# A change to a kernel

A Trainium2 kernel in raw Bass. Each change is traced through the code before it is run; then its result is given, and at the end why.

## The inputs

From the reference program:

~~~python
D_MODEL = 1024
BATCH = 1
SEQ = 1024
DEPTH = 1
GRID_W = 64
CTX_LEN = 256
MIX_DIM = D_MODEL
ATT_DIM = MIX_DIM // 2
CONV_DIM = MIX_DIM - ATT_DIM
HEAD_DIM = 64
N_HEADS = ATT_DIM // HEAD_DIM
NA_ROWS = 8
NA_COLS = 16
CONV_WIDTH = 31
D_FF = 4 * D_MODEL
IN_PROJ_DIM = 3 * ATT_DIM + 2 * CONV_DIM
N_MOD = 6
ROPE_BASE = 10000.0
EPS = 1e-6
MEM_LEN = 256
N_HEADS_MLA = 8
QK_NOPE_DIM = 64
QK_ROPE_DIM = 32
QK_HEAD_DIM = QK_NOPE_DIM + QK_ROPE_DIM
V_HEAD_DIM = 64
Q_LORA_RANK = 3 * D_MODEL // 8
KV_LORA_RANK = D_MODEL // 4
MLA_WIDTH = N_HEADS_MLA * V_HEAD_DIM
CONV_WIDTH_2 = D_MODEL // 2
CONV_K = 3
N_HEADS_MEM = 4
MEM_HEAD_DIM = 128
MEM_WIDTH = N_HEADS_MEM * MEM_HEAD_DIM
N_BRANCH = 3
Q_BLOCK = 128
IN_SIZES = (Q_LORA_RANK, KV_LORA_RANK, QK_ROPE_DIM,
            CONV_WIDTH_2, CONV_WIDTH_2, CONV_WIDTH_2,
            MEM_WIDTH,
            MLA_WIDTH, CONV_WIDTH_2, MEM_WIDTH,
            N_BRANCH * D_MODEL)
IN_WIDTH = sum(IN_SIZES)
def setup_inputs(seed=0):
    out = dict(first_inputs(seed))
    for name, value in second_inputs(seed + 1).items():
        if name != "x":
            out[name + "_2"] = value
    return out
def setup_inputs(seed=0):
    import zlib
    import numpy as np
    out = dict(_drawn_inputs(seed))
    spreads = {}
    factors = {'ctx': 2.682,
     'norm1_g': 8.0,
     'norm2_g': 5.147,
     'dw_bias': 8.0,
     'conv_ln_g': 8.0,
     'conv_ln_b': 8.0,
     'rpb': 6.693,
     'b_gate_2': 4.6,
     'q_norm_g_2': 8.0,
     'kv_norm_g_2': 7.921,
     'q_head_g_2': 8.0,
     'k_head_g_2': 8.0,
     'mem_norm_g_2': 8.0,
     'mem_q_g_2': 8.0,
     'mem_k_g_2': 8.0,
     'conv_b_2': 6.959}
    for name, (base, spread) in spreads.items():
        noise = np.random.default_rng([zlib.crc32(name.encode()), seed]).standard_normal(out[name].shape)
        drawn = base * np.exp(spread * noise) if base else spread * noise
        out[name] = __import__('jax').numpy.asarray(drawn.astype(out[name].dtype))
    for name, factor in factors.items():
        out[name] = (out[name] * factor).astype(out[name].dtype)
    return out
~~~

## The kernel

This version passes the check below. Parts that the changes do not touch are left out, as marked.

~~~python
import collections
import itertools
from contextlib import ExitStack
import numpy as np
import concourse.bass as bass
from concourse import mybir
F32 = mybir.dt.float32
F32R = mybir.dt.float32r
I32 = mybir.dt.int32
ALU = mybir.AluOpType
ACT = mybir.ActivationFunctionType
AX = mybir.AxisListType.X
P = 128
T = 1024
TT = T // P
# ... lines 16 to 18 left out
CTX = 256
# ... lines 20 to 23 left out
HD = 64
# ... lines 25 to 27 left out
Q_ROWS, Q_COLS = 8, 16
K_ROWS, K_COLS = 12, 32
WIN = K_ROWS * K_COLS
KEYS = CTX + WIN
NKT = KEYS // P
# ... lines 33 to 53 left out
N_UNITS = sum(n for _, n in STAGE_UNITS)
# ... lines 55 to 71 left out
SHARED = {tag: (kind, stages[:i]) for kind, stages in KINDS.items() for i, (tag, _) in enumerate(stages)}
COUNTS = {f"{tag}_{what}": 1 for tag, _ in KINDS["rms"] for what in ("root", "rs", "spread")} \
# ... lines 74 to 76 left out
def build(nc, x_t, ctx_t, mem_t, w_ada, w_ada_late, units, small, rope_c, rope_s, na_bias, positions, out, x_spill,
# ... lines 78 to 82 left out
    def fixed(name, shape, offset, dt=F32):
        return nc.alloc_sbuf_tensor_at(name, [P, *shape], dt, offset=base + offset)
    def place(name, shape, kib, dt=F32):
        return nc.alloc_sbuf_tensor_at(name, [P, *shape], dt, offset=arena + int(kib * 1024))
    KIB = 1024
# ... lines 88 to 90 left out
    tmp = fixed("tmp", [4, T], 24 * KIB)
# ... lines 92 to 110 left out
    ctx_sb = place("ctx_sb", [KD, CTX], 36)
    hc_hi = place("hc_hi", [KD, CTX], 44, F32R)
    hc_lo = place("hc_lo", [KD, CTX], 52, F32R)
# ... lines 114 to 117 left out
    k_ctx = place("k_ctx", [4, CTX], 17)
    v_ctx = place("v_ctx", [2, HALF], 21)
    v_out = place("v_out", [2, TT, P], 25)
    q_t = place("q_t", [4, TT, P], 44)
    q_rot = [place(f"q_rot{j}", [TT, P], at) for j, at in enumerate([165, 169, 173, 33])]
    sin1 = place("sin1", [T], 60)
    conv = place("conv", [4, T], 64)
# ... lines 125 to 130 stand in the diff
    na_prob_t = place("na_prob_t", [2, 2, NKT, P], 143)
    bias_t = [place("bias0", [2, KEYS], 37)] + [fixed(f"bias{n}", [2, KEYS], (19 + 5 * n) * KIB) for n in range(1, 4)]
    mixa_hi = place("mixa_hi", [4, T], 96, F32R)
    mixa_lo = place("mixa_lo", [4, T], 112, F32R)
# ... lines 135 to 179 left out
    mem_sb = place("mem_sb", [KD, CTX], 168)
    mem_sum = place("mem_sum", [2, CTX], 176)
    hm_hi = place("hm_hi", [KD, CTX], 128, F32R)
    hm_lo = place("hm_lo", [KD, CTX], 136, F32R)
    m_k = place("m_k", [MH, CTX], 160)
# ... lines 185 to 200 left out
    region = nc.alloc_psum_tensor("region", [P, 2, T], F32)
    aux = nc.alloc_psum_tensor("aux", [P, T], F32)
    pv = nc.alloc_psum_tensor("pv", [P, 2, HALF], F32)
    pv_flat = pv[:].rearrange("p a b -> p (a b)")
    sems = {}
    def sem(name):
        tag, _, what = name.partition("_")
        if tag in SHARED:
            name = f"{SHARED[tag][0]}_{what}"
        if name not in sems:
            sems[name] = nc.alloc_semaphore(name)
        return sems[name]
    def reach(e, name, value):
        tag, _, what = name.partition("_")
        if tag in SHARED:
            kind, before = SHARED[tag]
            value = value + sum(COUNTS.get(f"{t}_{what}", n) for t, n in before)
        e.wait_ge(sem(name), value)
    raw_loaded = [sem("raw_loaded_0"), sem("raw_loaded_1")]
    free = [sem("region_free_0"), sem("region_free_1")]
# ... lines 221 to 225 left out
        def next_use(self):
            self.use += 1
            return self.use - 1
        def add(self, name, n=1):
            self.count[name] = self.count.get(name, 0) + n
            return self.count[name]
    def wait_region(e, use):
        if use >= 2:
            e.wait_ge(free[use % 2], use // 2)
    def copy(e, dst, src, **kw):
        return e.activation(dst, src, ACT.Copy, **kw)
# ... lines 237 to 240 left out
    def project(pe, use, unit, xh, xl, nk, width=T, m=P, off=0, step=P, wait_k=None, half_done=None, beside=None):
# ... lines 242 to 244 left out
        for lo in range(0, width, HALF):
            n = min(HALF, width - lo)
            for k in range(nk):
                if wait_k is not None and lo == 0:
                    wait_k(k)
                if beside is not None and lo:
                    beside(k)
                w = slice(off + k * step, off + k * step + m)
                last = mm3(pe, region[0:m, r, lo:lo + n], w_hi[:, s, w], w_lo[:, s, w],
                           xh[:, k, lo:lo + n], xl[:, k, lo:lo + n], k == 0, k == nk - 1)
            if half_done is not None and lo == 0:
# ... lines 256 to 329 left out
    def meet(e, pos, engines=2):
# ... lines 331 to 334 left out
    def rms_act(e, ch, tag, src, nk, width, n, scale_from_ready=None, tmp=tmp, rs=3, root=True):
# ... lines 336 to 344 left out
    def root_act(e, tag, dst, src, n, eps):
        e.activation(dst, src, ACT.Sqrt, scale=1.0 / n, bias=eps).then_inc(sem(f"{tag}_root"), 1)
# ... lines 347 to 350 left out
    def rms_pe(e, tag, nk, width, tmp=tmp):
        column_sums(e, tag, lambda k: tmp[:, k % 2], nk, width)
    def rms_dve(e, ch, tag, width, tmp=tmp, rs=3):
        inverse_dve(e, tag, 1, tmp[:, rs, 0:width])
    def norm_act(e, ch, tag, nk, width, hi, scale, bias, func=ACT.Identity, tmp=tmp):
        for k in range(nk):
            t = tmp[:, k % 2, 0:width]
            reach(e, f"{tag}_nm", k + 1)
            e.activation(t, t, func, scale=scale(k), bias=bias(k) if bias else 0.0).then_inc(sem(f"{tag}_af"), 1)
            reach(e, f"{tag}_af", k + 1)
            copy(e, hi[:, k, 0:width], t).then_inc(sem(f"{tag}_hi"), 1)
    def norm_dve(e, ch, tag, nk, width, src, hi, lo, tmp=tmp, rs=None):
        def low(k):
            reach(e, f"{tag}_hi", k + 1)
            e.tensor_tensor(lo[:, k, 0:width], tmp[:, k % 2, 0:width], hi[:, k, 0:width].bitcast(F32),
# ... lines 366 to 375 left out
    def split_act(e, tag, k, dst, src):
        copy(e, dst, src).then_inc(sem(f"{tag}_hi"), 1)
# ... lines 378 to 380 left out
    def ada_pe(e, g):
# ... lines 382 to 384 left out
        for k in range(KD):
            quarter = slice(32 * (k % 4), 32 * (k % 4) + 32)
            last = e.matmul(pv[quarter, 0, 0:HALF], silu_wide[:, k], ada_buf[g][:, k], start=(k < 4), stop=(k >= 4))
            if k >= 4:
                last.then_inc(sem("ada_mm"), 1)
    def ada_turn_pe(e, g):
# ... lines 391 to 394 left out
        for m in range(4):
            last = e.matmul(pv[:, 1, 8 * g + 2 * m:8 * g + 2 * m + 2], ada_row[:, g % 2, m * P:(m + 1) * P], quad, start=True, stop=True)
        last.then_inc(sem("ada_tr"), 1)
    def ada_row_act(e, g):
# ... lines 399 to 401 left out
        copy(e, ada_row[:, g % 2], pv[:, 0, 0:HALF]).then_inc(sem("ada_row"), 1)
    def two_streams(first, n):
        return der[:, 0:96].rearrange("p (two c) -> p c two", two=2)[:, first:first + n]
    def ada_mod_dve(e, ch, g):
        reach(e, "ada_tr", g + 1)
        made = two_streams(0, 16).rearrange("p (s k) two -> p s k two", s=2)[:, :, 2 * g:2 * g + 2]
        turned = pv[:, 1, 8 * g:8 * g + 8].rearrange("p (s k two) -> p s k two", s=2, two=2)
# ... lines 409 to 412 left out
        ch(e.scalar_tensor_tensor(out=der[:, 64:80].rearrange("p (two k) -> p k two", two=2)[:, 2 * g:2 * g + 2],
                                  in0=two_streams(8 + 2 * g, 2), scalar=1.0, in1=gain, op0=ALU.add, op1=ALU.mult))
# ... lines 415 to 421 left out
    def first_norm_act(e, k):
        t = tmp[:, k % 2]
        reach(e, "n1_nm", k + 1)
        e.activation(t, t, ACT.Identity, scale=a1[:, k:k + 1], bias=mod_x[:, k:k + 1]).then_inc(sem("n1_af"), 1)
        reach(e, "n1_af", k + 1)
        copy(e, h_hi[:, k], t).then_inc(sem("n1_hi"), 1)
# ... lines 428 to 445 left out
    def first_pair_pe(e, pos):
        assert pos.use % 2 == 0 and UNIT0["u"] % 2 == 0
        def blocks(a, b):
            for k in range(a, b):
                reach(e, "n1_lo", k + 1)
                w = slice(k * P, k * P + P)
                for n in range(2):
                    if k == 0:
                        e.wait_ge(unit_split, UNIT0["u"] + n + 1)
                    for lo in (0, HALF):
                        last = mm3(e, region[:, n, lo:lo + HALF], w_hi[:, n, w], w_lo[:, n, w],
                                   h_hi[:, k, lo:lo + HALF], h_lo[:, k, lo:lo + HALF], k == 0, k == KD - 1)
# ... lines 458 to 486 left out
    def constants_dve(e, ch):
        ch(e.memset(eps_col, EPS))
        e.sem_inc(sem("eps"), 1)
        reach(e, "consts", 4)
        e.tensor_reduce(quad, ident[:].rearrange("p (q c) -> p c q", c=32)[:, 0:2], AX, ALU.add).then_inc(sem("quad"), 1)
        reach(e, "small_ld", 16)
        ch(e.tensor_scalar(qh_s, sp_("qh"), QK ** -0.5, None, ALU.mult))
# ... lines 494 to 499 stand in the diff
        reach(e, f"late_ld{n % 2}", 16 * (n // 2 + 1))
        for k in range(KD):
            quarter = slice(32 * (k % 4), 32 * (k % 4) + 32)
            last = e.matmul(late_out[quarter], silu_wide[:, k], w_raw[:, n % 2, k * P:(k + 1) * P], start=(k < 4), stop=(k >= 4))
            if k >= 4:
                last.then_inc(sem("late_used"), 1)
    def late_turn_pe(e, n):
        reach(e, "late_row", n + 1)
        return e.matmul(late_turned[:, 2 * n:2 * n + 2], late_row[:], quad, start=True, stop=True)
# ... lines 509 to 516 stand in the diff
        ch(e.tensor_tensor(mod_x[:, 16:16 + N_LATE], turned[:, :, 0], sp_("b_ada", N_LATE, 16), ALU.add))
        ch(e.scalar_tensor_tensor(out=a2, in0=mod_x[:, 32:40], scalar=1.0, in1=sp_("norm2", 8), op0=ALU.add, op1=ALU.mult))
    SWAP = [(i + 16) % 32 for i in range(32)]
    def proj1_pe(e, pos):
        first_pair_pe(e, pos)
        rms_pe(e, "rc", KD, CTX)
# ... lines 523 to 525 left out
        for j in range(4):
# ... lines 527 to 529 left out
            project(e, use, UNIT0["k"] + j, hc_hi, hc_lo, KD, width=CTX,
                    wait_k=(lambda k: reach(e, "nc_lo", k + 1)) if j == 0 else None).then_inc(unit_done, 1)
        def turn_v(j):
# ... lines 533 to 538 left out
            for t in range(2):
                last = e.transpose(pv[:, 0, t * P:(t + 1) * P], v_ctx_raw[:, j % 2, t * P:(t + 1) * P], ident[:])
            last.then_inc(sem("v_tr"), 1)
        for j in range(4):
# ... lines 543 to 545 left out
            project(e, use, UNIT0["v"] + j, hc_hi, hc_lo, KD, width=CTX).then_inc(unit_done, 1)
# ... lines 547 to 559 left out
    def by_tile(x, rb):
        return x.rearrange("p (b c) n -> p b c n", b=2)[:, rb].rearrange("p c (r n) -> p r c n", n=Q_COLS)
    def by_row(x, rb):
        return x[:, rb * HALF:(rb + 1) * HALF].rearrange("p (r c n) -> p r c n", c=4, n=Q_COLS)
    def proj1_act(e, pos, ch):
        def v_out_act(j):
# ... lines 566 to 568 left out
            copy(e, v_out[:, j % 2], aux[:].rearrange("p (t c) -> p t c", c=P)).then_inc(sem("v_turned"), 1)
            reach(e, "v_turned", j + 1)
            e.dma_start(v_spill[j].rearrange("(t p) c -> p t c", p=P), v_out[:, j % 2]).then_inc(sem(f"v_spill{j % 2}"), 16)
        for j in range(4):
            use = pos.next_use()
            reach(e, "k_part", j + 1)
            if j >= 2:
                reach(e, "rope_done", j - 1)
            copy(e, tmp[:, 2 + j % 2], region[:, use % 2]).then_inc(free[use % 2], 1)
            use = pos.next_use()
            e.wait_ge(unit_done, UNIT0["k"] + j + 1)
            copy(e, k_ctx[:, j], region[:, use % 2, 0:CTX]).then_inc(free[use % 2], 1)
        for j in range(4):
            use = pos.next_use()
            reach(e, "v_part", j + 1)
            if j < 2:
                reach(e, "rope_done", 3 + j)
            else:
                reach(e, "v_tr", j - 1)
            copy(e, tmp[:, 2 + j % 2], region[:, use % 2]).then_inc(free[use % 2], 1)
            e.wait_ge(free[use % 2], use // 2 + 1)
            e.sem_inc(sem("v_copied"), 1)
            use = pos.next_use()
            e.wait_ge(unit_done, UNIT0["v"] + j + 1)
            copy(e, v_ctx_raw[:, j % 2], region[:, use % 2, 0:CTX]).then_inc(free[use % 2], 1)
            e.wait_ge(free[use % 2], use // 2 + 1)
            e.sem_inc(sem("v_copied"), 1)
            if j:
                v_out_act(j - 1)
        for j in range(4):
            use = pos.next_use()
# ... lines 600 to 611 stand in the diff
        taps = iter(range(N_TAPS))
        def some_taps(n):
            for _ in range(n):
                conv_tap(e, ch, next(taps))
        e.memset(bias_t[0][:, :, 0:CTX], 0.0).then_inc(sem("bias_zero"), 1)
# ... lines 617 to 619 left out
        for j in range(4):
# ... lines 621 to 627 left out
            some_taps(10)
        reach(e, "rope1_ld", 32)
        for j in range(4):
# ... lines 631 to 634 left out
            ch(e.stream_shuffle(tmp[:, 0], src, SWAP))
            ch(e.tensor_tensor(tmp[:, 0], tmp[:, 0], sin1[:], ALU.mult))
            ch(e.tensor_tensor(k_rot[:, j], src, cos1[:], ALU.mult))
            e.tensor_tensor(k_rot[:, j], k_rot[:, j], tmp[:, 0], ALU.add).then_inc(sem("rope_done"), 1)
            reach(e, "rope_done", j + 1)
            some_taps(4)
        for j in range(4):
            pos.next_use(), pos.next_use()
# ... lines 643 to 651 stand in the diff
            ch(e.stream_shuffle(tmp[:, 0], src, SWAP))
            ch(e.tensor_tensor(tmp[:, 0], tmp[:, 0], sin1[:], ALU.mult))
            ch(e.tensor_tensor(src, src, cos1[:], ALU.mult))
            for rb in range(2):
                last = e.tensor_tensor(by_tile(q_rot[j], rb), by_row(src, rb), by_row(tmp[:, 0], rb), ALU.add)
                if rb:
                    last.then_inc(sem("rope_done"), 1)
# ... lines 659 to 664 stand in the diff
        e.tensor_copy(v_ctx[:, :, j * P:(j + 1) * P], pv[:, 0, 0:2 * P].rearrange("p (t c) -> p t c", c=P))\
            .then_inc(sem("v_ctx_turned"), 1)
    class Attention:
        def __init__(self, tag, heads, nkeys, bufs, score, v_of, store, bias=None, extra=None, beside_pe=None, beside_dve=None,
# ... lines 669 to 675 left out
        def s(self, what):
            return sem(f"{self.tag}_{what}")
        def pe(self, e, pos):
            uses = {}
            def scores(i):
                use = uses[i] = pos.next_use()
# ... lines 682 to 692 left out
            def values(i):
# ... lines 694 to 700 left out
                for b in range(self.nkt):
                    last = e.matmul(pv[:, i % 2, 0:P], self.prob_t[:, i % 2, b], self.v_of(i, b),
# ... lines 703 to 711 left out
        def act(self, e, pos, ch):
            def exps(i):
# ... lines 714 to 722 left out
                if not self.bias:
                    reach(e, self.tag + "_prob", i + 1)
                    e.sem_inc(free[use % 2], 1)
            def move(i):
# ... lines 727 to 729 left out
                copy(e, self.prob_t[:, i % 2, 0:self.split], aux[:, 0:self.split * P].rearrange("p (b k) -> p b k", k=P))\
# ... lines 731 to 738 left out
        def dve(self, e, pos, ch):
# ... lines 740 to 765 left out
            def store(i):
# ... lines 767 to 771 left out
                e.tensor_scalar(dst, pv[:, i % 2, cols], inv_sum[:, i % 4:i % 4 + 1], None, ALU.mult)\
# ... lines 773 to 781 left out
                    store(i - 3)
                if self.extra:
                    self.extra(e, ch, i)
            reach(e, self.tag + "_stored", self.n)
    NA_N = HEADS // 2 * TT
    def na_pe(e, pos):
        assert pos.use % 2 == 0
        def scores(i):
            j, q = divmod(i, TT)
            rb, cb = divmod(q, 4)
            if q == 0:
                reach(e, "q_t", 2 * j + 2)
                reach(e, "rope_done", 5 + j)
# ... lines 795 to 805 stand in the diff
                for s in range(2):
                    at = CTX + lo * K_COLS
                    last = e.matmul(region[:, s, at:at + n * K_COLS].rearrange("p (r c) -> p r c", c=K_COLS),
                                    q_rot[j][rows[s], q], keys[rows[s], lo:lo + n], start=True, stop=True)
                    if lo:
                        last.then_inc(sem("na_scored"), 1)
        def turn(i):
# ... lines 813 to 822 left out
            for s in range(2):
                last = e.transpose(pv[:, 1, s * P:(s + 1) * P], p[:, s, 4 * P:5 * P], ident[:])
            last.then_inc(sem("na_turned"), 1)
        def values(i):
            j, q = divmod(i, TT)
# ... lines 828 to 866 stand in the diff
            if i >= 2:
                reach(e, "na_summed", 2 * (i - 1))
            copy(e, na_prob_t[:, i % 2, s, 0:4], aux[:, s * HALF:(s + 1) * HALF].rearrange("p (b k) -> p b k", k=P))\
                .then_inc(sem("na_pt_act"), 1)
        def exps(i, s):
            c = 2 * (i % 4) + s
            reach(e, "na_most", 2 * i + s + 1)
            p = na_prob[:, i % 3, s]
            e.activation(p, p, ACT.Exp, scale=-1.0, bias=na_neg[:, c:c + 1], accum_out=na_sum[:, c:c + 1])\
                .then_inc(sem("na_exp"), 1)
        def norm(i):
            c, p = 2 * (i % 4) + 1, na_prob[:, i % 3, 1]
            reach(e, "na_inv", i + 1)
            e.activation(p, p, ACT.Copy, scale=na_inv[:, c:c + 1]).then_inc(sem("na_prob_act"), 1)
# ... lines 881 to 895 stand in the diff
        return dst[:, j].rearrange("p (r c) -> p r c", c=W_GRID)[:, 8 * rb:8 * rb + Q_ROWS, Q_COLS * cb:Q_COLS * cb + Q_COLS]
    N_BIAS = 3 * NA_N // 4
# ... lines 898 to 903 stand in the diff
            if i >= 3:
                reach(e, "na_turned", 3 * (i - 2))
            reach(e, "na_scored", 2 * i + s + 1)
            n = bias_of(i)
            if s == 0:
# ... lines 909 to 917 stand in the diff
            e.reciprocal(na_inv[:, c:c + 2], na_sum[:, c:c + 2]).then_inc(sem("na_inv"), 1)
            reach(e, "na_inv", i + 1)
            p = na_prob[:, i % 3, 0]
            e.tensor_scalar(p, p, na_inv[:, c:c + 1], None, ALU.mult).then_inc(sem("na_prob"), 1)
        def move(i):
            reach(e, "na_turned", 3 * i + 3)
            if i >= 2:
                reach(e, "na_summed", 2 * (i - 1))
            e.tensor_copy(na_prob_t[:, i % 2, :, 4], pv[:, 1, 0:2 * P].rearrange("p (s k) -> p s k", k=P))\
                .then_inc(sem("na_pt_dve"), 1)
# ... lines 928 to 953 stand in the diff
        pos.use += 2 * NA_N + 2
    def v_pair_load(e, j, cs):
        first = FIRST_COL[cs]
        for r in range(4):
            src = v_spill[j].rearrange("(g r c) f -> r c g f", r=4, c=W_GRID)[r, first:first + K_COLS]
            e.dma_start(v_pair[j % 2][r * K_COLS:(r + 1) * K_COLS, cs], src).then_inc(sem(f"v_pair_ld{j % 2}"), 16)
    def bias_load(e, n):
        if n >= 4:
            reach(e, "na_most", 2 * max(i for i in range(NA_N) if bias_of(i) == n - 4) + 2)
        e.dma_start(bias_t[n % 4][:, :, CTX:], na_bias[n]).then_inc(sem(f"bias_ld{n % 4}"), 16)
# ... lines 964 to 968 left out
    def conv_tap(e, ch, n):
        j, k = divmod(n, TAPS)
        src, w = glu[:, j, k:k + T], sp_("dww", 1, j * TAPS + k)
        if k == 0:
            ch(e.tensor_scalar(conv[:, j], src, w, sp_("dwb", 1, j), ALU.mult, ALU.add))
        else:
            ch(e.scalar_tensor_tensor(out=conv[:, j], in0=src, scalar=w, in1=conv[:, j], op0=ALU.mult, op1=ALU.add))
        if k == TAPS - 1:
            e.sem_inc(sem("conv_done"), 1)
    def conv_sum_pool(e):
        reach(e, "rope_done", 8)
# ... lines 980 to 984 left out
    def ln_mean_pe(e):
        reach(e, "conv_sum", 3)
        for lo in (0, HALF):
            last = e.matmul(region[:, 0, lo:lo + HALF], ones[:], conv_sum[:, lo:lo + HALF], start=True, stop=True)
# ... lines 989 to 999 left out
    def ln_deviation_dve(e, use, j):
# ... lines 1001 to 1004 left out
        if j == 3:
            reach(e, "ln_dev", 4)
            e.sem_inc(free[0], 1)
# ... lines 1008 to 1011 left out
    def ln_act(e, pos, ch):
# ... lines 1013 to 1015 left out
        reach(e, "na_lo", NA_N)
# ... lines 1017 to 1027 left out
    mix_hi, mix_lo = Joined(mixa_hi, mixc_hi), Joined(mixa_lo, mixc_lo)
    def out1_blocks(e, pos, n, a, b):
# ... lines 1030 to 1032 left out
        for k in range(a, b):
            if k >= 4 and n == 0:
                reach(e, "lnn_lo", k - 3)
            if k == 0:
                reach(e, "na_lo", NA_N)
            w = slice(k * P, k * P + P)
            for lo in (0, HALF):
                t = slice(lo, lo + HALF)
# ... lines 1041 to 1069 left out
    def r2_spread_pe(e, h):
        reach(e, "r2_rs", h + 1)
        for q in range(4):
            pick = ident[:, 32 * q:32 * q + 1].broadcast_to([P, P])
            last = e.matmul(pv[:, h, q * P:(q + 1) * P], pick, tmp[:, 3, h * P:(h + 1) * P], start=True, stop=True)
        last.then_inc(sem("r2_spread"), 1)
    def out1_dve(e, pos, ch):
        reach(e, "x_again", 16)
        for j in range(7):
# ... lines 1079 to 1088 left out
            for step in range(3 * j, min(3 * j + 3, 16)):
                angle_dve(e, ch, step)
        use = pos.next_use()
        def last(h):
# ... lines 1093 to 1099 left out
            if h:
                reach(e, "r2_half", 2)
                e.sem_inc(free[use % 2], 1)
# ... lines 1103 to 1111 left out
        for i in range(2 * KD):
# ... lines 1113 to 1118 left out
            e.tensor_tensor(n2_slots[:, i % 4], x1[:, k, t], pv[:, h], ALU.mult).then_inc(sem("n2_nm"), 1)
# ... lines 1120 to 1138 left out
    def out1_act(e, pos, ch):
# ... lines 1140 to 1161 left out
        def high(i):
            h, k = divmod(i, KD)
            reach(e, "n2_af", i + 1)
            copy(e, h2_hi[:, k, h * HALF:(h + 1) * HALF], n2_slots[:, i % 4]).then_inc(sem("n2_hi"), 1)
        for i in range(2 * KD):
            k, slot = i % KD, n2_slots[:, i % 4]
            reach(e, "n2_nm", i + 1)
            e.activation(slot, slot, ACT.Identity, scale=a2[:, k:k + 1], bias=mod_x[:, 24 + k:25 + k]).then_inc(sem("n2_af"), 1)
# ... lines 1170 to 1210 left out
    def mlp_pe(e, pos):
# ... lines 1212 to 1249 left out
        e.sem_inc(unit_done, SKIPPED_UNITS)
# ... lines 1251 to 1285 left out
    def mlp_act(e, pos, ch, high):
        u0 = UNIT0["mlp"]
        near, far = slice(0, HALF), slice(HALF, T)
        def first_square(f):
# ... lines 1290 to 1296 left out
            copy(e, ff_hi[:, f], buf).then_inc(sem("ff_hi"), 1)
        def unit_high(u):
            e.wait_ge(unit_done, u - 1)
            e.wait_ge(raw_loaded[u % 2], 16 * (u // 2 + 1))
            copy(e, w_hi[:, u % 2], w_raw[:, u % 2]).then_inc(sem("hi_split"), 1)
# ... lines 1302 to 1317 left out
        for _ in range(KD):
            pos.next_use()
        for g in range(1, MLP_GROUPS):
            for i in range(2):
                pair = mlp_pairs[2 * (g - 1) + i]
                def square(n, f, t, src=None):
# ... lines 1324 to 1330 left out
                    copy(e, ff_hi[:, f, t], b).then_inc(sem("ff_hi"), 1)
# ... lines 1332 to 1349 left out
        for d in range(KD):
            high(min(c + d + 5, c + KD))
            e.wait_ge(x1_added, 8 * (MLP_GROUPS - 2) + d + 1)
            e.activation(h2_hi[:, d], x1[:, d], ACT.Identity, scale=both_g[:, d:d + 1]).then_inc(sem("nu_hi"), 1)
# ... lines 1354 to 1358 left out
            e.activation(nf_sum[:, 1 if d else 3], x1[:, d], ACT.Square, scale=sp_("final", 1, d)).then_inc(sem("nf_sq"), 1)
# ... lines 1360 to 1375 left out
        for _ in range(FF_TILES):
# ... lines 1377 to 1444 left out
    def n3_act(e, pos):
        for k in range(KD):
            t = tmp[:, k % 2]
            reach(e, "n3_nm", k + 1)
            e.activation(t, t, ACT.Identity, scale=both_g[:, k:k + 1]).then_inc(sem("n3_af"), 1)
# ... lines 1450 to 1454 left out
            copy(e, h2_hi[:, k], t).then_inc(sem("n3_hi"), 1)
            if k in (2, 3):
                use = pos.next_use()
                e.wait_ge(unit_done, UNIT0["lat"] + k - 1)
                copy(e, q_lat[:, k - 2], region[:, use % 2]).then_inc(free[use % 2], 1)
    def n3_dve(e, pos):
# ... lines 1461 to 1463 left out
        def scale(i):
# ... lines 1465 to 1485 left out
    def nf_act(e, pos, ch):
# ... lines 1487 to 1489 left out
        e.activation(nf_b, nf_b, ACT.Sqrt, scale=1.0 / D).then_inc(sem("nf_root"), 1)
        e.activation(rs1[:], nf_a, ACT.Sqrt).then_inc(sem("rs1_root"), 1)
    RR = slice(NOPE, P)
# ... lines 1493 to 1538 left out
    def lat_act(e, pos, ch):
# ... lines 1540 to 1543 left out
        for i in range(LATS):
# ... lines 1545 to 1547 left out
            else:
                use = pos.next_use()
                e.wait_ge(unit_done, UNIT0["lat"] + i + 1)
                copy(e, dst, region[:, use % 2]).then_inc(free[use % 2], 1)
# ... lines 1552 to 1557 left out
        use = pos.next_use()
        e.wait_ge(unit_done, UNIT0["lat"] + LATS + 1)
        copy(e, k_pe[RR], region[RR, use % 2]).then_inc(free[use % 2], 1)
        norm_act(e, ch, "nk", NKVL, T, kvl_hi, lambda k: sp_("kvn", 1, k), None)
    def lat_dve(e, pos, ch):
# ... lines 1563 to 1565 left out
        e.sem_inc(sem("rs1_ready"), 1)
# ... lines 1567 to 1580 left out
    def k_turn_dve(e, ch, h):
        r, step = RR, h - 1
# ... lines 1583 to 1599 left out
    class Heads:
        def __init__(self, tag, heads, scale, wide=None):
# ... lines 1602 to 1612 left out
        def pe(self, e, pos, meanwhile=None):
# ... lines 1614 to 1654 left out
        def act(self, e, pos, ch):
# ... lines 1656 to 1669 left out
            for h, head in enumerate(self.heads):
# ... lines 1671 to 1680 left out
                copy(e, head.dst[0:head.made], region[0:head.made, use % 2, 0:head.width]).then_inc(free[use % 2], 1)
# ... lines 1682 to 1687 left out
        def dve(self, e, pos, ch, beside=None):
            tag = self.tag
            def finish(h):
# ... lines 1691 to 1697 left out
                e.sem_inc(sem(f"{tag}_sc"), 1)
            late = 2 if self.wide else 1
# ... lines 1700 to 1739 left out
    def uv_act(e, pos, ch):
        for g in range(4):
# ... lines 1742 to 1749 left out
            if g == 1:
                reach(e, "hd_sc", HEADS + 1)
                e.wait_ge(unit_done, UNIT0["uv"])
                copy(e, q_hi[:, 0], q_h[:, 0]).then_inc(sem("qk_hi"), 1)
                copy(e, k_hi[:, 0], k_h[:, 0]).then_inc(sem("qk_hi"), 1)
# ... lines 1755 to 1761 left out
    def mla_pe(e, pos):
        assert pos.use % 2 == 0
        uses = {}
# ... lines 1765 to 1802 left out
    def mla_act(e, pos, ch):
        def hi(h, full, high):
            if h >= 2:
                reach(e, "mla_scored", TT * (h - 1))
            copy(e, high[:, h % 2], full[:, h]).then_inc(sem("qk_hi"), 1)
# ... lines 1808 to 1834 left out
    def mla_dve(e, pos, ch):
# ... lines 1836 to 1845 left out
        def norm(i, s):
            m = 2 * i + s
            reach(e, "mla_exp", m + 1)
            e.sem_inc(free[s], 1)
# ... lines 1850 to 1894 left out
    def gate_act(e, pos, ch, tag, units):
        for j in range(4):
# ... lines 1897 to 1902 left out
            copy(e, o_hi[:, j], tmp[:, 2 + j % 2]).then_inc(sem(f"{tag}_hi"), 1)
    def gate_dve(e, pos, ch, tag, src=None):
# ... lines 1905 to 1913 left out
    def branch_pe(e, pos, b, lo_tag, beside=None):
# ... lines 1915 to 1926 left out
    def branch_act(e, pos, ch, b, behind=None):
# ... lines 1928 to 1939 left out
    def branch_dve(e, pos, ch, b, first=False, behind=None, ahead=None):
        u0 = UNIT0[f"br{b}"]
        for p in range(4):
# ... lines 1943 to 1945 left out
            for dd in range(2):
# ... lines 1947 to 1956 left out
                if first:
                    e.sem_inc(sem(f"br{b}_used"), 1)
# ... lines 1959 to 1988 left out
    def far_act(e, tag, sums_at, k):
        for n, (which, slot) in enumerate(FAR_ORDER):
            reach(e, f"{tag}_made", 3 * k + n + 1)
            copy(e, sums_at[0][which][:, k], far_f32[:, slot]).then_inc(sem(f"{tag}_hi"), 1)
    def last_sum_dve(e, ch, tag, sums_at, ks=range(4)):
# ... lines 1994 to 2006 left out
    def last_far_act(e, tag, units):
        e.wait_ge(unit_done, units)
        for k in range(4):
            reach(e, f"{tag}_made", 12 + k + 1)
            copy(e, h2_hi[:, k, HALF:], far_f32[:, k]).then_inc(sem(f"{tag}_hi"), 1)
# ... lines 2012 to 2047 left out
        def __init__(self, src, load, step, free_at, ends=None):
            self.src, self.load, self.step, self.free_at, self.ends = src, load, step, free_at, ends
    chunks = []
    def add_pair_chunks(pair, free_of, ends=(None, None)):
        a11, a12, a21, a22 = pair.blocks
        l11, l12, _, l22 = pair.loads
        s = 4 * pair.n
        for j, (src, load, step) in enumerate([(a11, l11, None), (a11, None, s + 3), (a21, None, s + 2), (pair.diff, None, s + 1),
                                               (a12, l12, None), (a11, None, s + 4), (a22, l22, None)]):
# ... lines 2057 to 2090 left out
    for g in range(1, MLP_GROUPS):
        for i in range(2):
            u, c, n = UNIT0["mlp"] + 8 * g + 2 * i, 22 * (g - 1) + 7 * i, 2 * (g - 1) + i
            s11, _, l11 = take(u, 0)
            s21, _, l21 = take(u + 1, 0)
            sd, freed, _ = take()
            s22, _, l22 = take(u + 1, 1)
            s12, _, l12 = take(u, 1)
# ... lines 2099 to 2104 left out
        for d in range(KD):
            c = tile_chunk(g) + d
            s, _, ld = take(UNIT0["mlp"] + 8 * g + 4 + d // 2, d % 2)
# ... lines 2108 to 2168 left out
        use = pos.next_use()
# ... lines 2170 to 2173 left out
        for lo in (0, HALF):
# ... lines 2175 to 2181 left out
    def highs_act(e):
        def high(upto):
            while high.next < min(upto, N_CHUNKS):
# ... lines 2185 to 2191 left out
                copy(e, w_hi[at], c.src).then_inc(sem("chunk_hi"), 1)
        high.next = 0
        return high
    def low_pool(e, c):
        reach(e, "chunk_hi", c + 1)
        e.tensor_tensor(w_lo[chunk_of(c)], chunks[c].src, w_hi[chunk_of(c)].bitcast(F32), ALU.subtract).then_inc(chunk_ready, 1)
        if chunks[c].ends is not None:
            e.wait_ge(chunk_ready, c + 1)
            e.sem_inc(unit_split, 1)
# ... lines 2201 to 2224 left out
    def mlp_chunks_pool(e):
# ... lines 2226 to 2235 left out
        e.sem_inc(unit_split, SKIPPED_UNITS)
        e.sem_inc(sem("hi_split"), SKIPPED_UNITS)
# ... lines 2238 to 2254 left out
    def pair_copy_act(e, pair):
# ... lines 2256 to 2258 left out
        copy(e, pair.work[0], pair.banks[0]).then_inc(first_copy, 1)
# ... lines 2260 to 2283 left out
    def cv_act(e, pos, high):
        for n in range(8):
# ... lines 2286 to 2297 left out
            if n % 2:
                reach(e, "cv_o", j + 1)
                copy(e, o_hi[:, j], z).then_inc(sem("cv_hi"), 1)
# ... lines 2301 to 2387 left out
    tmp_m = place("tmp_m", [4, CTX], 80)
    mem_heads = Heads("mh", [
        Head(UNIT0["mkq"] + h, 0, True, (h2_hi, h2_lo), KD, P, P, P, q_mem[:, h], scaled(mq_s)) for h in range(MH)
    ] + [
        Head(UNIT0["mkq"] + MH + h, 0, True, (hm_hi, hm_lo), KD, P, P, P, m_k[:, h], scaled(sp_("mk")),
             ready=(lambda e, k: reach(e, "nm_lo", k + 1)) if h == 0 else None, width=CTX) for h in range(MH)], mem_scale)
# ... lines 2394 to 2402 left out
    def mem_sums_pe(e):
        reach(e, "mem_sum", 2 * KD - 1)
        e.matmul(aux[:, 0:CTX], ones[:], mem_sum[:, 0], start=True, stop=True).then_inc(sem("mem_mm"), 1)
# ... lines 2406 to 2422 left out
    def mv_act(e, pos):
        for p in range(2):
            use = pos.next_use()
            e.wait_ge(unit_done, UNIT0["mv"] + 2 * p + 2)
            copy(e, m_v[:, :, 256 * p:256 * p + 256],
                 region[:, use % 2].rearrange("p (t c) -> p t c", c=HALF)[:, :, 0:256]).then_inc(free[use % 2], 1)
    def mem_score(e, i, dst):
        h, t = divmod(i, TT)
        return e.matmul(dst[:, 0:CTX], q_mem[:, h, t * P:(t + 1) * P], m_k[:, h], start=True, stop=True)
    mem_att = Attention("ma", MH, CTX, (prob, prob_t), mem_score, lambda i, b: m_v[:, b, P * (i // TT):P * (i // TT) + P],
# ... lines 2433 to 2441 left out
        ch(e.scalar_tensor_tensor(out=x3[:, j], in0=x3[:, j], scalar=sp_("final", 1, j), in1=rs1_again[:],
                                  op0=ALU.mult, op1=ALU.mult))
# ... lines 2444 to 2447 left out
    def out2_act(e, pos, ch):
# ... lines 2449 to 2453 left out
        for k in range(KD):
            reach(e, "br1_used", k + 1)
            copy(e, y_hi[:, k], y[:, k]).then_inc(sem("y_hi"), 1)
    def out2_dve(e, pos, ch):
# ... lines 2458 to 2461 left out
        for j in range(8):
            use = pos.next_use()
            if j < 7:
# ... lines 2465 to 2467 left out
                e.sem_inc(free[use % 2], 1)
# ... lines 2469 to 2478 left out
    with nc.Block() as block:
        @block.sync
        def _(sp):
# ... lines 2482 to 2496 left out
            def late_load(n):
                if n >= 2:
                    reach(sp, "late_used", 4 * (n - 1))
                else:
                    sp.wait_ge(unit_split, ATTN_SPLIT - 1 + n)
                sp.dma_start(w_raw[:, n % 2], w_ada_late[n]).then_inc(sem(f"late_ld{n % 2}"), 16)
            reach(sp, "bias_zero", 1)
            bias_load(sp, 0)
            reach(sp, "v_spill0", 32)
            reach(sp, "v_spill1", 32)
# ... lines 2507 to 2528 stand in the diff
            for s in range(2):
                sp.sem_inc(raw_loaded[s], 16 * SKIPPED_UNITS // 2)
                sp.wait_ge(chunk_ready, slot_free(s))
                load(UNIT0["lat"] + s, s)
# ... lines 2533 to 2561 left out
        def _(pool):
# ... lines 2563 to 2603 left out
        def _(act):
# ... lines 2605 to 2609 left out
            act.dma_start(sin1[:], rope_s).then_inc(sem("rope1_ld"), 16)
            act.dma_start(cos1[:], rope_c).then_inc(sem("rope1_ld"), 16)
# ... lines 2612 to 2621 left out
            rms_act(act, ch, "rc", lambda k: ctx_sb[:, k], KD, CTX, D, rs=2)
            u_act(act, pos, range(1))
            norm_act(act, ch, "nc", KD, CTX, hc_hi, lambda k: a1c[:, k:k + 1], lambda k: mod_c[:, k:k + 1])
# ... lines 2625 to 2646 left out
            root_act(act, "rm", tmp_m[:, 3], aux[:, 0:CTX], D, eps_col)
            norm_act(act, ch, "nm", KD, CTX, hm_hi, lambda k: sp_("memn", 1, k), None, tmp=tmp_m)
# ... lines 2649 to 2667 left out
        def _(dve):
# ... lines 2669 to 2710 left out
        def _(pe):
# ... lines 2712 to 2831 left out
    pos = np.stack([t // W_GRID, t % W_GRID]).astype(np.float32)
# ... lines 2833 to 2877 left out
~~~

## The check

Each version is built for the chip and then run in the instruction-level simulator with its race detector on. The run must end, and the outputs must be finite and agree with the reference within bounds. A version can fail by a data race, a semaphore race, a deadlock, NaN or inf, wrong values, a read of memory that it has not written, or a refusal by the build. The simulator fills memory that was never written with NaN and refuses most reads of bytes that still belong to an earlier tile. The race detector takes semaphore waits and drains, with what follows from them, as order. Queue order serves between TensorE's matmuls and transposes, except in the row-tile case below; on another engine it does not order a compute instruction's write after an earlier compute instruction's read, whatever the distance. It also counts as data races, when nothing orders them, two engines on one PSUM bank and 32-partition quadrant, reads included; two matmuls from different row tiles of one tiling mode into one bank and quadrant; and two Pool instructions in which different Q7 cores both read or both write the same 16 partitions, the cores being counted from each operand's start partition. A wait on an engine's compute instruction covers its earlier compute instructions. Most reads of SBUF or PSUM bytes last written under another tensor's name are refused, padding included.

## Change 1, to the kernel above

~~~diff
--- before.py
+++ after.py
@@ -125,6 +125,8 @@
     k_rot = place("k_rot", [4, T], 80)
     cos1 = place("cos1", [T], 160)
     late_row = place("late_row", [P], 178)
+    q3_raw = place("q3_raw", [T], 108)
+    q3_swapped = place("q3_swapped", [T], 124)
     v_ctx_raw = fixed("v_ctx_raw", [2, CTX], 28 * KIB)
     v_pair = [place("v_pair0", [4, 4, P], 25), place("v_pair1", [4, 4, P], 153)]
     na_prob = place("na_prob", [3, 2, KEYS], 128)
@@ -494,6 +496,7 @@
         ch(e.tensor_tensor(both_g, sp_("final", 8), sp_("norm_2", 8), ALU.mult))
         ch(e.tensor_scalar(mq_s, sp_("mq"), P ** -0.5, None, ALU.mult))
     N_LATE = 32
+    LATE_TWICE = 16
     late_out = region[:, 0, KEYS:KEYS + P]
     late_turned = region[:, 1, KEYS:KEYS + 2 * N_LATE]
     def late_pe(e, n):
@@ -509,8 +512,6 @@
     def late_act(e, n):
         reach(e, "late_used", 4 * (n + 1))
         copy(e, late_row[:], late_out).then_inc(sem("late_row"), 1)
-        reach(e, "late_row", n + 1)
-        e.sem_inc(free[0], 1)
     def late_end_dve(e, ch):
         reach(e, "late_tr", 1)
         turned = late_turned.rearrange("p (n two) -> p n two", two=2)
@@ -600,12 +601,13 @@
             e.wait_ge(unit_done, UNIT0["q"] + j + 1)
             if j < 2:
                 reach(e, "v_tr", 3 + j)
-            else:
-                reach(e, "rope_done", 3 + j)
+            elif j == 2:
+                reach(e, "rope_done", 5)
             for rb in range(2):
                 e.activation(by_tile(q_t[:, j], rb), by_row(region[:, use % 2], rb), ACT.Copy, scale=HD ** -0.5)\
                     .then_inc(sem("q_t"), 1)
-            e.activation(tmp[:, 2 + j % 2], region[:, use % 2], ACT.Copy, scale=HD ** -0.5).then_inc(free[use % 2], 1)
+            e.activation(q3_raw[:] if j == 3 else tmp[:, 2 + j % 2], region[:, use % 2], ACT.Copy, scale=HD ** -0.5)\
+                .then_inc(free[use % 2], 1)
             if j == 0:
                 v_out_act(3)
     def proj1_dve(e, pos, ch):
@@ -643,9 +645,13 @@
             if j:
                 v_ctx_dve(e, j - 1)
             some_taps(6)
-        for j in range(4):
+        some_taps(1)
+        for j in range(3):
             if j == 1:
                 v_ctx_dve(e, 3)
+                some_taps(3)
+            if j == 2:
+                some_taps(3)
             use = pos.next_use()
             e.wait_ge(free[use % 2], use // 2 + 1)
             src = tmp[:, 2 + j % 2]
@@ -659,6 +665,9 @@
                 else:
                     ch(last)
             reach(e, "rope_done", 5 + j)
+        for n in range(1, 4):
+            e.memset(bias_t[n][:, :, 0:CTX], 0.0).then_inc(sem("bias_zero"), 1)
+        some_taps(3)
         return taps
     def v_ctx_dve(e, j):
         reach(e, "v_tr", j + 1)
@@ -795,11 +804,11 @@
             uses = [pos.next_use(), pos.next_use()]
             keys = k_rot[:, j].rearrange("p (r c) -> p r c", c=W_GRID)[:, 4 * rb:4 * rb + K_ROWS, FIRST_COL[cb]:FIRST_COL[cb] + K_COLS]
             rows = [slice(0, 64), slice(64, 128)]
-            for s in range(2):
-                wait_region(e, uses[s])
-            late_pe(e, i)
             if i:
-                late_turn_pe(e, i - 1)
+                reach(e, "na_most", 2 * i)
+            else:
+                for s in range(2):
+                    wait_region(e, uses[s])
             for s in range(2):
                 e.matmul(region[:, s, 0:CTX], q_t[rows[s], j, q], k_ctx[rows[s], j], start=True, stop=True)
             for lo, n in ((0, 8), (8, 4)):
@@ -828,39 +837,48 @@
             rb, cb = divmod(q, 4)
             reach(e, "na_pt_act", 2 * i + 2)
             reach(e, "na_pt_dve", i + 1)
-            if i:
-                reach(e, "na_lo", i)
+            if i >= 2:
+                reach(e, "na_lo", i - 1)
             if q == 0:
                 reach(e, f"v_pair_ld{j % 2}", 256 * (j // 2 + 1))
             for b in range(NKT):
                 for s in range(2):
                     d = slice(64 * s, 64 * s + 64)
                     v = v_ctx[:, b, j * P + 64 * s:j * P + 64 * s + 64] if b < 2 else v_pair[j % 2][:, cb, rb + b - 2, d]
-                    last = e.matmul(pv[d, 0, 0:P], v, na_prob_t[:, i % 2, s, b], start=(b == 0), stop=(b == NKT - 1))
+                    last = e.matmul(pv[d, 0, i % 2 * P:(i % 2 + 1) * P], v, na_prob_t[:, i % 2, s, b], start=(b == 0), stop=(b == NKT - 1))
                     if b == NKT - 1:
                         last.then_inc(sem("na_summed"), 1)
         reach(e, "rope_done", 4)
         reach(e, "v_turned", 4)
         reach(e, "v_ctx_turned", 4)
+        def late(n):
+            if n:
+                late_turn_pe(e, n - 1)
+            late_pe(e, n)
         for i in range(NA_N + 3):
             if i < NA_N:
                 scores(i)
+                if i > LATE_TWICE:
+                    late(i)
+                elif i:
+                    late(i - 1)
             if 2 <= i < NA_N + 2:
                 turn(i - 2)
             if i == NA_N:
-                wait_region(e, pos.use + 1)
+                reach(e, "na_most", 2 * NA_N)
                 late_turn_pe(e, N_LATE - 1).then_inc(sem("late_tr"), 1)
             if i == NA_N + 1:
-                wait_region(e, pos.use)
                 ln_mean_pe(e)
             if i >= 3:
                 values(i - 3)
+            if i == LATE_TWICE:
+                late(i)
         pos.use += 2
     def na_act(e, pos, ch):
         def hi(i):
             j, q = divmod(i, TT)
             reach(e, "na_summed", 2 * i + 2)
-            copy(e, na_out(mixa_hi, j, q), pv[:, 0, 0:P].rearrange("p (r n) -> p r n", n=Q_COLS))\
+            copy(e, na_out(mixa_hi, j, q), pv[:, 0, i % 2 * P:(i % 2 + 1) * P].rearrange("p (r n) -> p r n", n=Q_COLS))\
                 .then_inc(sem("na_hi"), 1)
         def move(i, s):
             reach(e, "na_turned", 3 * i + 1 + s)
@@ -881,15 +899,19 @@
         for i in range(NA_N + 4):
             if i >= 4:
                 hi(i - 4)
+            if i == LATE_TWICE + 1:
+                late_act(e, LATE_TWICE)
             if 1 <= i < NA_N + 1:
                 norm(i - 1)
             for s in range(2):
                 if i < NA_N:
                     exps(i, s)
-                if s == 0 and i < NA_N:
-                    late_act(e, i)
                 if 2 <= i < NA_N + 2:
                     move(i - 2, s)
+            if LATE_TWICE < i < NA_N:
+                late_act(e, i)
+            elif 0 < i <= LATE_TWICE:
+                late_act(e, i - 1)
         pos.use += 2 * NA_N + 2
     def na_out(dst, j, q):
         rb, cb = divmod(q, 4)
@@ -898,6 +920,7 @@
     def bias_of(i):
         j, q = divmod(i, TT)
         return 6 * j + 3 * (q // 4) + [0, 1, 1, 2][q % 4]
+    LAST_TAP = NA_N - 1
     def na_dve(e, pos, ch, taps):
         def most(i, s):
             c = 2 * (i % 4) + s
@@ -909,9 +932,6 @@
                 reach(e, f"bias_ld{n % 4}", 16 * (n // 4 + 1))
             e.tensor_tensor_reduce(na_prob[:, i % 3, s], region[:, s, 0:KEYS], bias_t[n % 4][:, s], -1.0, 3.0e38,
                                    ALU.add, ALU.min, na_neg[:, c:c + 1]).then_inc(sem("na_most"), 1)
-            if s:
-                reach(e, "na_most", 2 * i + s + 1)
-                e.sem_inc(free[s], 1)
         def norm(i):
             c = 2 * (i % 4)
             reach(e, "na_exp", 2 * i + 2)
@@ -928,26 +948,44 @@
         def lo(i):
             j, q = divmod(i, TT)
             reach(e, "na_hi", i + 1)
-            e.tensor_tensor(na_out(mixa_lo, j, q), pv[:, 0, 0:P].rearrange("p (r n) -> p r n", n=Q_COLS),
+            e.tensor_tensor(na_out(mixa_lo, j, q), pv[:, 0, i % 2 * P:(i % 2 + 1) * P].rearrange("p (r n) -> p r n", n=Q_COLS),
                             na_out(mixa_hi, j, q).bitcast(F32), ALU.subtract).then_inc(sem("na_lo"), 1)
+        last_use = pos.next_use()
+        def last_rope(step):
+            if step == 0:
+                e.wait_ge(free[last_use % 2], last_use // 2 + 1)
+                ch(e.stream_shuffle(q3_swapped[:], q3_raw[:], SWAP))
+            if step == 1:
+                ch(e.tensor_tensor(q3_swapped[:], q3_swapped[:], sin1[:], ALU.mult))
+            if step == 2:
+                ch(e.tensor_tensor(q3_raw[:], q3_raw[:], cos1[:], ALU.mult))
+            if step == 3:
+                ch(e.tensor_tensor(by_tile(q_rot[3], 0), by_row(q3_raw, 0), by_row(q3_swapped, 0), ALU.add))
+                e.tensor_tensor(by_tile(q_rot[3], 1), by_row(q3_raw, 1), by_row(q3_swapped, 1), ALU.add)\
+                    .then_inc(sem("rope_done"), 1)
         left = list(taps)
-        for n in range(1, 4):
-            e.memset(bias_t[n][:, :, 0:CTX], 0.0).then_inc(sem("bias_zero"), 1)
+        share = len(left) + 4
         for i in range(NA_N + 4):
-            if i >= 4:
+            if i >= NA_N:
                 lo(i - 4)
             if 1 <= i < NA_N + 1:
                 norm(i - 1)
             if i < NA_N:
                 most(i, 0)
                 most(i, 1)
+            if 5 <= i <= NA_N:
+                lo(i - 5)
             if 2 <= i < NA_N + 2:
                 move(i - 2)
-            for n in left[len(left) * i // NA_N:len(left) * (i + 1) // NA_N]:
-                conv_tap(e, ch, n)
+            if 2 <= i < 6:
+                last_rope(i - 2)
+            for _ in range(0 if i >= LAST_TAP else share * (i + 1) // LAST_TAP - share * i // LAST_TAP - (2 <= i < 6)):
+                conv_tap(e, ch, left.pop(0))
             if i == NA_N:
+                reach(e, "na_most", 2 * NA_N)
+                e.sem_inc(free[0], NA_N)
                 late_end_dve(e, ch)
-                e.sem_inc(free[1], 1)
+                e.sem_inc(free[1], NA_N + 1)
             if i > NA_N:
                 ln_deviation_dve(e, pos.use, i - NA_N - 1)
         ln_deviation_dve(e, pos.use, 3)
@@ -2507,22 +2545,25 @@
             for cs in range(4):
                 v_pair_load(sp, 0, cs)
             late_load(0)
+            reach(sp, "bias_zero", 4)
+            bias_load(sp, 1)
             late_load(1)
-            reach(sp, "bias_zero", 4)
-            for n in range(1, 4):
-                bias_load(sp, n)
+            bias_load(sp, 2)
+            bias_load(sp, 3)
             loads = iter(range(4, N_BIAS))
             for i in range(NA_N):
-                if i + 2 < N_LATE:
-                    late_load(i + 2)
                 if i + 1 == NA_N or bias_of(i + 1) != bias_of(i):
                     for n in itertools.islice(loads, 1):
                         bias_load(sp, n)
-                if i < 4:
-                    v_pair_load(sp, 1, i)
+                if 5 <= i < 9:
+                    if i == 5:
+                        reach(sp, "rope_done", 8)
+                    v_pair_load(sp, 1, i - 5)
                 if TT + 3 <= i < TT + 7 or 2 * TT + 3 <= i < 2 * TT + 7:
                     reach(sp, "na_summed", 2 * (i // TT * TT))
                     v_pair_load(sp, i // TT + 1, i % TT - 3)
+                if i + 2 < N_LATE:
+                    late_load(i + 2)
             reach(sp, "late_used", 4 * N_LATE)
             load_range(ATTN_SPLIT, UNIT0["mlp"] + 8)
             mlp_blocks_sp(sp)
~~~

### Trace

1. The diff, hunk by hunk.
- Allocation: `q3_raw` at 108 KiB and `q3_swapped` at 124 KiB, each 4 KiB.
- Late constants: `LATE_TWICE = 16`; `late_act` loses its wait on `late_row` and its increment of `free[0]`.
- `proj1_act`: q unit 3 goes to `q3_raw` instead of `tmp[:, 3]`; the `rope_done` wait stays only for j=2.
- `proj1_dve`: three ropes instead of four, 10 extra taps, and the memsets of bias 1..3.
- `na_pe`: `scores(i)` waits `na_most` 2*i instead of the region waits; late work moves after the scores; `values` alternates between two halves of `pv[:, 0]` and waits `na_lo` i-1.
- `na_act`: `hi` follows the halves; `late_act` moves to the end of the trip.
- `na_dve`: last rope inside the loop, `lo` reordered, taps spread anew, `free` raised in bulk at the end.
- SP: loads reordered, with a wait on `rope_done` 8.

2. New buffers. `mixa_hi` is 16 KiB at 96, so `q3_raw` (108..112) is its row 3; `q3_swapped` (124..128) is row 3 of `mixa_lo`. Row 3 is first written for tile 24. Tile 24's scores wait `rope_done` 8, which the last rope raises, and `hi(24)` waits `na_summed`, so that reuse is ordered. ACT writes `q3_raw` after `unit_done`, and DVE reads it after `free[last_use % 2]`; `q3_swapped` is written whole by the shuffle before it is read. Earlier tenants of these bytes are in lines left out.

3. Does the memset of bias 1..3 hit a live `tmp`? Bias 1..3 cover 24..39 KiB of the fixed area, which are the `tmp` rows. DVE has finished ropes 0..2 (`reach(e, "rope_done", 5 + j)`), `v_ctx_dve(e, 3)` waited `v_tr` 4, and unit 3 no longer writes `tmp`. SP waits `bias_zero` 4 before loading biases 1..3. Ordered.

4. `v_pair1` (153..161 KiB) overlaps `cos1` (160..164). The last rope reads `cos1` up to tile 4, and SP's `reach(sp, "rope_done", 8)` precedes the load. Ordered.

5. Taps. If 124 is the total, 80 earlier ones plus 1+3+3+3 leave 34, and `share` is 38. Over trips 0..30 the sum is 38 less 4 rope steps, or 34. Each trip has at least one share since 38 > 31, so no pop fails.

6. Region use counts. `free[0]` previously got 32 increments in this phase from `late_act`; DVE now adds `NA_N` = 32. `free[1]` got 32+1 and now gets `NA_N + 1`. `last_use` is taken before `pos.use += 2 * NA_N + 2`, so the parity expected by PE is kept. Totals match.

7. PSUM layout. KEYS = 256 + 12*32 = 640. `region[:, 0]` has 1024 fp32, two banks: columns 0..511 and 512..1023. Scores with lo=8 write columns 512..639, in the second bank. `late_out` is columns 640..767, in that same second bank. `late_turned` is columns 640..703 of `region[:, 1]`, in the same bank as the tail of the s=1 scores.

8. Is `late_pe` ordered against DVE's `most` now? Trip i=1 of PE: `scores(1)` waits `na_most` 2, writes both sides and raises `na_scored` to 3 and 4. Next comes `late(0)`, that is `late_pe(e, 0)`, whose only wait is `late_ld0` at 16. Its matmuls write `late_out[quarter]` for all four quarters.
DVE's `most(1, 0)` waits `na_scored` 3, which is raised before `late(0)`, and reads `region[:, 0, 0:KEYS]`, including columns 512..639. No wait places `late(0)` after `most(1, 0)`; `na_most` 4 is waited only in `scores(2)`. No wait of `most(1, 0)` covers `late(0)` either, because it is later on PE than the increment.
The Trainium skill's PSUM page states that a TensorE write and a VectorE read of one bank and quadrant collide even at different columns. Before the change `late_pe` preceded the scores, so `na_scored` covered it.

9. Does a DMA wait restore the order? The first `late_load`s come before the loop. In the middle, `late(8)` at i=9 needs `late_load(8)`, issued on SP trip 6 after bias waits on tiles at most 6. That says nothing about `most(9, 0)`. The collision stays open on every such trip, and also for `late(i)` beyond tile 16 (i=20: `late_load(20)` on SP trip 18).

10. The same bank from ACT. `late_act(0)` reads `late_out` at the end of ACT trip 1, after `exps(1, 1)`, thus after `na_most` 4. PE's `scores(2)` also waits only for `na_most` 4 and then writes columns 512..639 of that bank. With the `free[0]` handshake removed, these two are unordered as well.

11. `late_turn_pe(n - 1)` writes the second bank of `region[:, 1]` after the scores of tile i, while `most(i, 1)` reads columns 512..639 there. It waits only `late_row` n, raised by ACT after `exps` of tile i-1 (or the start of the trip at tile 17). Unordered too.

12. The halves of `pv[:, 0]`. Both are in one 2 KiB bank. `values(i)` waits `na_lo` i-1, so `lo(i-2)`. ACT's `hi(i-1)` runs in trip i+3, after `move(i)` in trip i+2, so the `na_pt_act` wait does not cover it. PE may write one half while ACT or DVE reads the other: the same kind of conflict.

13. The tail of `lo`. At DVE trip 32, `lo(28)` runs first and `lo(27)` only afterwards. `na_lo` 28 is then raised by `lo(28)`, and `values(29)`, waiting for 28, may overwrite half 1 while `lo(27)` still needs it. This is a byte-level race.

14. Could a deadlock come earlier? `late(2)` at PE trip 3 needs `late_row` 2, which ACT gives at the end of trip 2 after `turn(0)` of PE trip 2. At trip 16, `late(16)` needs `late_row` 16 after `turn(14)`, which PE issued before it. `late_act(16)` is early in ACT trip 17. SP's wait for `rope_done` 8 is met in DVE trip 5, which needs only late chunks already loaded. `values(28)` needs `na_lo` 27, which `lo(26)` gives at trip 31. No cycle is seen.

15. Weighing. Space, tap counts, the bias memsets and the wait cycle hold. The bank conflict between `late_pe` and `most` exists from tile 1 on any schedule, since no semaphore connects them; the ACT read and the `pv` halves follow. The forecast is that the race detector reports a PSUM bank conflict in the attention phase.

Verdict before the run: it fails with a data race (chance of passing: 4 in 100).

### Result

The version failed with a data race.

~~~text
PsumBankConflict: PSUM bank conflict (core 0): DVE READ(region) and the earlier PE WRITE(region) both use PSUM bank 1, partitions 0-31, and nothing orders them: the earlier instruction is PE instruction #1301 and engine DVE is only synchronized with PE instructions through #1295.
Prior Instruction I-10827 :  PE Matmult out=[dt.float32@region_set+640:[[2048, 32], [1, 128]]] in=[dt.float32@w_raw_49_set+512:[[2048, 128], [1, 128]], dt.float32@silu_wide_57_set+128:[[256, 128], [1, 32]]] start_tensor_calc=False stop_tensor_calc=True tile_size=(128, 32) tile_position=(0, 0)  update:S[late_used]++1
Current Instruction I-6109 : DVE TENSOR_TENSOR_REDUCE_ADD_MIN wait:S[bias_ld1]>=16 out=[dt.float32@na_prob_88_set+1280:[[3840, 128], [1, 640]], dt.float32@der_56_set+90:[[152, 128], [1, 1]]] in=[dt.float32@region_set:[[2048, 128], [1, 640]], dt.float32@bias1_91_set:[[1280, 128], [1, 640]], 300000000000000000000000000000000000000, -1] isa_opcode=174 verify=True op_name=TENSOR_TENSOR_REDUCE_ADD_MIN rd1_en=True subdim=0 shape=CustomDveShape.TTSS imm2=0.0 row=1 perf_max=0 stateful=False 
~~~

## Trying a fix

Step 8 found it: the PE write to `region` column 640 (#1301) is a `late_pe` matmul after `scores(1)`, while the DVE read of 640 columns is `most(1, 0)`, synchronized only through #1295. Steps 10 to 13 name sibling faults, mended too.

~~~diff
--- before.py
+++ after.py
@@ -838,6 +838,6 @@
             reach(e, "na_pt_act", 2 * i + 2)
             reach(e, "na_pt_dve", i + 1)
-            if i >= 2:
-                reach(e, "na_lo", i - 1)
+            if i:
+                reach(e, "na_lo", i)
             if q == 0:
                 reach(e, f"v_pair_ld{j % 2}", 256 * (j // 2 + 1))
@@ -858,9 +858,8 @@
         for i in range(NA_N + 3):
             if i < NA_N:
+                if i:
+                    reach(e, "na_most", 2 * i)
+                    late(i if i > LATE_TWICE else i - 1)
                 scores(i)
-                if i > LATE_TWICE:
-                    late(i)
-                elif i:
-                    late(i - 1)
             if 2 <= i < NA_N + 2:
                 turn(i - 2)
@@ -873,4 +872,5 @@
                 values(i - 3)
             if i == LATE_TWICE:
+                reach(e, "na_most", 2 * i + 2)
                 late(i)
         pos.use += 2
@@ -967,6 +967,4 @@
         share = len(left) + 4
         for i in range(NA_N + 4):
-            if i >= NA_N:
-                lo(i - 4)
             if 1 <= i < NA_N + 1:
                 norm(i - 1)
@@ -974,6 +972,6 @@
                 most(i, 0)
                 most(i, 1)
-            if 5 <= i <= NA_N:
-                lo(i - 5)
+            if i >= 4:
+                lo(i - 4)
             if 2 <= i < NA_N + 2:
                 move(i - 2)
~~~

Late matmuls now follow `most(i - 1, 1)` and precede the scores, so `na_scored` covers them; `late_row`, waited before the next late chunk, orders the ACT read. `values(i)` waits for `lo(i - 1)`, which follows `most(i + 3, 1)`, whose scores PE issued earlier in that trip, so no cycle appears. Tap and `free` counts stay. The remaining risk is an earlier tenant of `q3_swapped` in left-out lines, or a left-out wait; passing is likelier than not. Chance of passing: 77 in 100.

The patched version passed the check.

The run confirms that the ordered version passes (not run on a chip); it tests no hunk alone. The patch cures the conflicts. "Late matmuls now follow `most(i - 1, 1)` and precede the scores" has two exceptions. `late(16)` follows `scores(16)` and waits for `na_most` 34, which its own wait for `late_row` 16 already implies. The last turn, `late_turn_pe(e, N_LATE - 1)`, follows `scores(31)` and is held by `na_most` 64, as in change 1. Given up are late work behind the scores and the slack of `values` over `lo`; the two halves of `pv[:, 0]` remain, no longer needed for order.

## Why change 1 failed

The deciding rule is the check's: two engines on one PSUM bank and quadrant need order between them, reads included. The Trainium skill's PSUM page reports that such a pair raises `PSUM_COLLISION` even at disjoint columns, mostly with wrong data read. Before the change `late_pe(e, i)` stood ahead of the scores, so `na_scored` covered it. A chip would be harmed whenever the two overlap (not run).

The trace in hindsight. The forecast was right. Steps 7 and 8 decided it, and they hold. Step 11 overlooks one call: the turn inside `late(16)` at tile 16 waits `late_row` 16, which ACT raises after `exps(16, 1)`, so that one is ordered after `most(16, 1)`.

Step 5 rested on a tap total in left-out lines, marked by "If"; step 2 left earlier tenants open.

The failing run settles only step 8. The further faults of steps 10 to 13 hold by the code, that one call apart; no run showed them singly. The patched version has none of them: the next late chunk waits `late_row` before PE writes the bank again, `values(i)` waits `na_lo` i, and `lo(i - 4)` runs in order.

To carry over. When TensorE work is moved past the matmul whose semaphore a reader waits for, check by PSUM bank and quadrant, not by column, whether any wait still orders the moved write against that reader.
